# A change to a kernel

A Trainium2 kernel in Tile. Each change is traced through the code before it is run; then its result is given, and at the end why.

## The reference

~~~python
import numpy as np
def setup_inputs():
    batch = 256
    channels = 256
    length = 4096
    return {
        "x": np.random.randn(batch, channels, length).astype(np.float32),
        "eps": np.float32(1e-5),
    }
def reference(x: np.ndarray, eps: np.float32) -> np.ndarray:
    mean = np.mean(x, axis=2, keepdims=True)
    var = np.var(x, axis=2, keepdims=True)
    return ((x - mean) / np.sqrt(var + eps)).astype(np.float32)
import numpy as _np_drawn
_drawn = setup_inputs
def setup_inputs():
    _np_drawn.random.seed(60284312)
    return _drawn()
~~~

## The kernel

This version passes the check below.

~~~python
from contextlib import ExitStack
import concourse.bass as bass
import concourse.tile as tile
from concourse import bass_utils, mybir
from concourse._compat import with_exitstack
@with_exitstack
def kernel_body(
    ctx: ExitStack,
    tc: tile.TileContext,
    x: bass.AP,
    eps: bass.AP,
    out: bass.AP,
):
    nc = tc.nc
    fp32 = mybir.dt.float32
    AX = mybir.AxisListType
    AF = mybir.ActivationFunctionType
    ALU = mybir.AluOpType
    P = 128
    K = 4
    BUFS = 3
    Q = 3072
    x_flat = x.flatten_outer_dims()
    out_flat = out.flatten_outer_dims()
    n, d = x_flat.shape
    assert n % (P * K) == 0 and d & (d - 1) == 0
    ntiles = n // (P * K)
    x_t = x_flat.rearrange("(t p k) d -> t p k d", p=P, k=K)
    out_t = out_flat.rearrange("(t p k) d -> t p k d", p=P, k=K)
    assert ntiles == 128
    half = K // 2
    pool = ctx.enter_context(tc.tile_pool(name="pool", bufs=1))
    psum = ctx.enter_context(tc.tile_pool(name="psum", bufs=1, space=bass.MemoryType.PSUM))
    eps_tile = pool.tile([P, 1], fp32)
    junk = psum.tile([P, d], fp32)
    X = [pool.tile([P, K, d], fp32, name=f"x{s}") for s in range(BUFS)]
    mean, ss, std, rstd, nbias = (
        [pool.tile([P, K], fp32, name=f"{name}{s}") for s in range(BUFS)]
        for name in ("mean", "ss", "std", "rstd", "nbias")
    )
    loaded = [nc.alloc_semaphore(f"loaded{s}") for s in range(BUFS + 1)]
    stored = [nc.alloc_semaphore(f"stored{s}") for s in range(BUFS + 1)]
    own_v = nc.alloc_semaphore("own_v")
    own_a = nc.alloc_semaphore("own_a")
    means = nc.alloc_semaphore("means")
    stds = nc.alloc_semaphore("stds")
    scaled = nc.alloc_semaphore("scaled")
    done = [nc.alloc_semaphore(f"done{s}") for s in range(BUFS + 1)]
    ready = nc.alloc_semaphore("ready")
    probed = nc.alloc_semaphore("probed")
    def take(engine, sem, count):
        engine.wait_ge(sem, count)
        engine.sem_clear(sem)
    V, A, S = nc.vector, nc.scalar, nc.sync
    def vector_tile(s, r0=0, k=K, ld=None, dn=None):
        x = X[s]
        ld = loaded[s] if ld is None else ld
        dn = done[s] if dn is None else dn
        own = 0
        def mine(instruction):
            nonlocal own
            own += 1
            return instruction.then_inc(own_v, 1)
        if ld:
            take(V, ld, 16)
        for r in range(r0, r0 + k):
            V.tensor_scalar(
                out=x[:, r, :], in0=x[:, r, :], scalar1=1.0 / d, scalar2=None, op0=ALU.mult, op1=ALU.add,
                accum_out=mean[s][:, r : r + 1],
            ).then_inc(means, 1)
        for b in range(r0, r0 + k, 2):
            c = slice(b, b + 2)
            final = b == r0 + k - 2
            if final:
                take(V, stds, (b - r0) // 2 + 1)
            else:
                V.wait_ge(stds, (b - r0) // 2 + 1)
            mine(V.reciprocal(out=rstd[s][:, c], in_=std[s][:, c]))
            V.wait_ge(own_v, own)
            mine(V.scalar_tensor_tensor(
                out=nbias[s][:, c], in0=mean[s][:, c], scalar=-1.0 / d, in1=rstd[s][:, c], op0=ALU.mult, op1=ALU.mult
            ))
            if final:
                take(V, own_v, own)
            else:
                V.wait_ge(own_v, own)
            if final:
                V.sem_inc(scaled, 1)
            for r in range(b, b + 2):
                c = slice(r, r + 1)
                f = slice(Q, d) if r == r0 + k - 1 else slice(0, d)
                V.tensor_scalar(
                    out=x[:, r, f], in0=x[:, r, f], scalar1=rstd[s][:, c], scalar2=nbias[s][:, c],
                    op0=ALU.mult, op1=ALU.add,
                ).then_inc(dn, 1)
    def scalar_tile(s, r0=0, k=K, ld=None, dn=None):
        x = X[s]
        dn = done[s] if dn is None else dn
        last = r0 + k - 1
        own = 0
        def mine(instruction):
            nonlocal own
            own += 1
            return instruction.then_inc(own_a, 1)
        for r in range(r0, last + 1):
            c = slice(r, r + 1)
            if own:
                A.wait_ge(own_a, own)
            if r == last:
                take(A, means, k)
            else:
                A.wait_ge(means, r - r0 + 1)
            mine(A.activation(
                out=junk, in_=x[:, r, :], func=AF.Square, bias=mean[s][:, c], scale=-float(d), accum_out=ss[s][:, c]
            ))
            if (r - r0) % 2:
                c = slice(r - 1, r + 1)
                if r == last:
                    take(A, own_a, own)
                else:
                    A.wait_ge(own_a, own)
                A.activation(
                    out=std[s][:, c], in_=ss[s][:, c], func=AF.Sqrt, bias=eps_tile, scale=1.0 / d**3
                ).then_inc(stds, 1)
        c = slice(last, last + 1)
        take(A, scaled, 1)
        A.activation(
            out=x[:, last, :Q], in_=x[:, last, :Q], func=AF.Identity, bias=nbias[s][:, c], scale=rstd[s][:, c]
        ).then_inc(dn, 1)
    def rows_of(ap, t):
        if isinstance(t, int):
            return ap[t]
        first, period, count, i = t
        ap = ap[first : first + period * (count - 1) + 1 : period]
        return ap[bass.ds(i, 1)].rearrange("o p k d -> p (o k) d")
    def store(s, t):
        take(S, done[s], K + 1)
        S.dma_start(out=rows_of(out_t, t), in_=X[s][:, :, :]).then_inc(stored[s], 16)
    def load(s, t, wait=True):
        if wait:
            take(S, stored[s], 16)
        S.dma_start(out=X[s][:, :, :], in_=rows_of(x_t, t)).then_inc(loaded[s], 16)
    def half_of(h):
        return slice(h * half, (h + 1) * half)
    def second(sems, s, h):
        return sems[BUFS] if h else sems[s]
    def store_half(s, t, h):
        r = half_of(h)
        take(S, second(done, s, h), half + 1)
        S.dma_start(out=out_t[t][:, r, :], in_=X[s][:, r, :]).then_inc(second(stored, s, h), 16)
    def halves(tile_fn, s, first):
        for h in range(2):
            ld = second(loaded, s, h) if first or h == 0 else False
            tile_fn(s, h * half, half, ld, second(done, s, h))
    last = ntiles - 1
    rounds = (ntiles - 5) // BUFS
    L0 = 2
    with tc.tile_critical():
        for h in range(2):
            r = half_of(h)
            S.dma_start(out=X[0][:, r, :], in_=x_t[0][:, r, :]).then_inc(second(loaded, 0, h), 16)
        load(1, 1, wait=False)
        store_half(0, 0, 0)
        store_half(0, 0, 1)
        load(2, 2, wait=False)
        store(1, 1)
        take(S, stored[BUFS], 16)
        load(0, 3)
        with S.Fori(0, rounds) as i:
            for t in range(L0, L0 + BUFS):
                store(t % BUFS, (t, BUFS, rounds, i))
                load((t + 2) % BUFS, (t + 2, BUFS, rounds, i))
        load(last % BUFS, last)
        store((last - 2) % BUFS, last - 2)
        store((last - 1) % BUFS, last - 1)
        store_half(last % BUFS, last, 0)
        store_half(last % BUFS, last, 1)
        take(S, stored[(last - 2) % BUFS], 16)
        for p in range(1, 16):
            e = slice(0, 128 + 8 * p)
            S.dma_start(out=out_t[last - 2][:p, 0, e], in_=X[(last - 2) % BUFS][:p, 0, e]).then_inc(probed, 16)
            take(S, probed, 16)
        for s in ((last - 1) % BUFS, last % BUFS, BUFS):
            take(S, stored[s], 16)
        V.memset(eps_tile, eps / d**2).then_inc(ready, 1)
        halves(vector_tile, 0, True)
        vector_tile(1)
        with V.Fori(0, rounds) as i:
            for j in range(BUFS):
                vector_tile((L0 + j) % BUFS)
        vector_tile((last - 2) % BUFS)
        vector_tile((last - 1) % BUFS)
        halves(vector_tile, last % BUFS, False)
        take(A, ready, 1)
        halves(scalar_tile, 0, True)
        scalar_tile(1)
        with A.Fori(0, rounds) as i:
            for j in range(BUFS):
                scalar_tile((L0 + j) % BUFS)
        scalar_tile((last - 2) % BUFS)
        scalar_tile((last - 1) % BUFS)
        halves(scalar_tile, last % BUFS, False)
_INS = ['x', 'eps']
_OUTS = [((256, 256, 4096), 'float32')]
_NUMBERS = {'eps': 9.999999747378752e-06}
def kernel(**inputs):
    import numpy as _np
    import concourse.bacc as _bacc
    import concourse.tile as _tile
    from concourse import mybir as _mybir
    from concourse.bass_utils import run_bass_kernel_spmd as _run
    nc = _bacc.Bacc("TRN2", target_bir_lowering=False, num_devices=1)
    arrays, args = {}, []
    for name in _INS:
        if name in _NUMBERS:
            args.append(_NUMBERS[name])
            continue
        a = _np.ascontiguousarray(inputs[name])
        if a.dtype.kind in "iu":
            a = a.astype(_np.int64)
        arrays[f"in_{name}_dram"] = a
        args.append(nc.dram_tensor(f"in_{name}_dram", a.shape, _mybir.dt.from_np(a.dtype), kind="ExternalInput").ap())
    for i, (shape, dtype) in enumerate(_OUTS):
        dt = _mybir.dt.from_np(_np.dtype(dtype))
        args.append(nc.dram_tensor(f"out_{i}_dram", shape, dt, kind="ExternalOutput").ap())
    with _tile.TileContext(nc) as tc:
        kernel_body(tc, *args)
    r = _run(nc, [arrays], core_ids=[0])
    got = tuple(r.results[0][f"out_{i}_dram"] for i in range(len(_OUTS)))
    return got[0]
~~~

## The check

Each version is built for the chip and then run in the instruction-level simulator with its race detector on. The run must end, and the outputs must be finite and agree with the reference within bounds. A version can fail by a data race, a semaphore race, a deadlock, NaN or inf, wrong values, a read of memory that it has not written, or a refusal by the build. The simulator fills memory that was never written with NaN and refuses most reads of bytes that still belong to an earlier tile. Tile gives a tile its slot at its first write; tiles of one tag take their slots in the order in which the code first writes them, while other ready work may be reordered; a deadlock over slots is found when the kernel is built.

## Change 1, to the kernel above

~~~diff
--- before.py
+++ after.py
@@ -177,9 +177,9 @@
         store_half(last % BUFS, last, 1)
         take(S, stored[(last - 2) % BUFS], 16)
         for p in range(1, 16):
-            e = slice(0, 128 + 8 * p)
+            e = slice(256 * p, 256 * p + 128 + 8 * p)
             S.dma_start(out=out_t[last - 2][:p, 0, e], in_=X[(last - 2) % BUFS][:p, 0, e]).then_inc(probed, 16)
-            take(S, probed, 16)
+        take(S, probed, 15 * 16)
         for s in ((last - 1) % BUFS, last % BUFS, BUFS):
             take(S, stored[s], 16)
         V.memset(eps_tile, eps / d**2).then_inc(ready, 1)
~~~

### Trace

1. The hunk has two edits. The free slice `e` of each probe DMA moves from `slice(0, 128 + 8 * p)` to `slice(256 * p, 256 * p + 128 + 8 * p)`, which touches DRAM `out_t[last - 2]` and SBUF `X[(last - 2) % BUFS]`. The `take(S, probed, 16)` inside the loop becomes one `take(S, probed, 15 * 16)` after it, which touches semaphore `probed`. No pool, tag or PSUM bank changes.

2. Constants. n = 65536, P*K = 512, so ntiles = 128, last = 127 and d = 4096. last - 2 = 125 and 125 % 3 = 2, so the probes read `X[2]`. last - 1 = 126 uses slot 0 and last uses slot 1. rounds = 123 // 3 = 41, so the loop stores tiles 2 to 124 and loads 4 to 126.

3. Are the slices in bounds? p = 1 gives 256 to 392, p = 8 gives 2048 to 2240, and p = 15 gives 3840 to 4088. The limit is 4096, so every access stays in row 0 of the slot and of the DRAM tile. Rows run from 136 to 248 elements, 544 to 992 bytes, with a contiguous last dim; each start is a multiple of 1024 bytes within the row. Source and destination shapes are both [p, 128 + 8p].

4. With the inner wait gone, all fifteen DMAs may be in flight at once. The Trainium skill on DMA says that two DMAs through one engine or queue are not ordered, so their destinations must not overlap. Slice p ends at 264p + 128 and the next begins at 256p + 256; the gap is 128 - 8p. It is 120 at p = 1, 64 at p = 8, and 16 at p = 14 (3824 against 3840). The gap stays positive for every adjacent pair, and starts increase, so no two probes write one element. The old slices all began at 0 and did overlap, but those were kept apart by the removed wait. The reads of `X[2]` would be harmless even if shared.

5. Do the probes collide with the full store of tile 125, which wrote the same DRAM bytes? `take(S, stored[(last - 2) % BUFS], 16)` sits just before the loop and stays. `store(2, 125)` is the only DMA pending on `stored[2]`: the preceding increment on it, from the store of tile 122, is taken by the load of tile 125 in the loop's last round (t = 123). That closes the write-after-write pair. The stores still in flight, tile 126 and both halves of tile 127, go to other t indices of `out_t`, hence other DRAM rows.

6. Can anything write `X[2]` while the probes read it? The final load is `load(1, 127)`, into slot 1. `vector_tile(2)` and `scalar_tile(2)` for tile 125 wrote it before `take(S, done[2], K + 1)`, which precedes the store on the same queue. The remaining compute is on slots 0 and 1. The activation of a later tile writes only `junk`, its own statistics and its own `X`. No later writer of slot 2 exists.

7. Semaphore `probed`: fifteen DMAs each add 16, for 240 in total. Can the wait for 240 pass early? The skill warns that DMAs sharing one semaphore may satisfy an intermediate threshold through each other's partial counts; on HWDGE the issuer posts 16 - k at once. With p = 1, k = 1, so 15 arrive immediately. An intermediate threshold would be unsafe, yet 240 is the full sum, and one missing engine leaves at most 239. There is exactly one set of increments that meets it.

8. The `sem_clear(probed)` inside `take` follows that wait on S, and no increment is outstanding then or issued afterwards. `probed` starts at 0 and has no other user, so neither a hang nor a clear against a pending increment appears. The count is reachable: range(1, 16) has fifteen trips.

9. Neighbours on S: the loop is followed by takes on `stored[0]`, `stored[1]` and `stored[3]`, each with one pending DMA and no dependence on the probes. V and A never wait on `probed`. Descriptors number a handful per engine, far below 65,535. The skill gives no limit on in-flight DMAs that fifteen would break.

10. Values: each probe copies the normalised data already stored at the same place, so the output is unchanged. The riskiest new access is the set of concurrent DRAM writes; it is closed by the disjoint `e` slices, with completion covered by `take(S, probed, 15 * 16)`. No fault was found, and the forecast is a pass.

Verdict before the run: it passes the check (chance of passing: 90 in 100).

### Result

The version passed the check. It also gave the right result on a Trainium2 chip.

## Why change 1 passed

A near version failed with a data race:

~~~text
RaceCondition: Single-core race (core 0)
WRITE(out_0_dram) without proper synchronization with prior op WRITE(out_0_dram) that updates probed to 16, but this WRITE only waited on probed >= 0. Both are SDMA packets (numbered per (queue, engine) ring, over the whole run, in the order their producers registered them): prior is packets on HWDGE queue of SP (qSPDynamicHW) engines 0 (#259 on engine 0); current is packets on HWDGE queue of SP (qSPDynamicHW) engines 0,1 (#260 on engine 0): same ring (engine 0), but no packet from #259 up to (not including) #260 carries DMB or WB, and a bit on the later packet itself orders nothing before it. [cut]
[cut]
~~~

From that version to this one:

~~~diff
--- before.py
+++ after.py
@@ -178,5 +178,5 @@
         take(S, stored[(last - 2) % BUFS], 16)
         for p in range(1, 16):
-            e = slice(0, 128 + 8 * p)
+            e = slice(256 * p, 256 * p + 128 + 8 * p)
             S.dma_start(out=out_t[last - 2][:p, 0, e], in_=X[(last - 2) % BUFS][:p, 0, e]).then_inc(probed, 16)
         take(S, probed, 15 * 16)
~~~

The easiest place to break is DRAM: fifteen probes write `out_t[last - 2][:p, 0, e]` with no wait between them, and every one includes partition 0. The rule, from the Trainium skill's DMA page, is that two DMAs through one engine or queue are not ordered; only the full completion count orders them. So the destinations must be disjoint, or a wait must separate them.

`e = slice(256 * p, 256 * p + 128 + 8 * p)` makes them disjoint. Slice p ends at 264p + 128, the next starts at 256p + 256, and the gap runs from 120 elements at p = 1 to 16 at p = 14; the last ends at 4088, below 4096.

The near version kept `e = slice(0, 128 + 8 * p)` with the same single wait. Its first two probes share elements 0 to 135 of partition 0. The message names two writes to `out_0_dram`: the prior raises `probed` to 16, the current one waited only for `probed >= 0`, and the shared ring on engine 0 orders nothing. Those are the p = 1 and p = 2 probes. In the original kernel the same overlapping slices were protected by `take(S, probed, 16)` inside the loop.

The earlier store of tile 125 is closed by `take(S, stored[(last - 2) % BUFS], 16)`, and the count by `take(S, probed, 15 * 16)`, the full sum of 240.

The trace in hindsight. Step 4 decided it: it recomputed the gap as 128 - 8p, and it named the overlap of the old slices, held apart only by the removed wait, which is the near version's fault. Step 7 took k = 1 for p = 1; the near version's message, with the prior write on engine 0 alone and the next on engines 0 and 1, agrees. The pass settles for the simulator that one wait for 240 followed by a clear is accepted on the shared semaphore, and step 9's open point, that fifteen probes in flight are accepted; the chip run gave the right result too. Whether the near version gives wrong output on a chip is not run.

To carry over. When a per-DMA wait inside a loop is replaced by one wait after it, compute whether each pair of DRAM destinations overlaps, because sharing a queue does not order the writes, and check that the final wait is the full sum of the increments.
